# A change to a kernel

A Trainium2 kernel in raw Bass. Each change is traced through the code before it is run; then its result is given, and at the end why.

## The inputs

From the reference program:

~~~python
D_MODEL = 1024
BATCH = 1
SEQ = 1024
DEPTH = 2
CTX_LEN = 256
GRID_W = 64
MIX_W = D_MODEL
FOURIER_W = MIX_W // 4
FOURIER_GROUPS = 4
FOURIER_GD = FOURIER_W // FOURIER_GROUPS
POOL_W = MIX_W // 4
POOL_WINDOWS = (2, 4, 8, 16)
POOL_GD = POOL_W // len(POOL_WINDOWS)
ATTN_W = MIX_W - FOURIER_W - POOL_W
QK_DIM = 64
V_DIM = 2 * QK_DIM
N_HEADS = ATTN_W // V_DIM
QK_W = N_HEADS * 2 * QK_DIM
Q_BLOCK = 128
ROPE_THETA = 10000.0
EPS = 1e-6
A_OFF = 0
B_OFF = A_OFF + FOURIER_W
Q_OFF = B_OFF + POOL_W
K_OFF = Q_OFF + QK_W
V_OFF = K_OFF + QK_W
G_OFF = V_OFF + ATTN_W
IN_W = G_OFF + MIX_W
DEPTH_2 = 1
CHUNK = 64
SUB = 16
N_SUB = CHUNK // SUB
A_HEADS = 8
A_DK = 128
A_KEY = A_HEADS * A_DK
A_DV = D_MODEL // A_HEADS
B_HEADS = 4
B_KEY = D_MODEL // 2
B_DK = B_KEY // B_HEADS
B_DV = D_MODEL // B_HEADS
B_RANK = 16
B_GATE_NORM = 16.0
C_HEADS = 8
C_DK = 128
C_KEY = C_HEADS * C_DK
C_DV = D_MODEL // C_HEADS
C_CONV = 4
C_QKV = 2 * C_KEY + D_MODEL
D_FF = 4 * D_MODEL
def setup_inputs(seed=0):
    out = dict(first_inputs(seed))
    for name, value in second_inputs(seed + 1).items():
        if name != "x":
            out[name + "_2"] = value
    return out
def setup_inputs(seed=0):
    import zlib
    import numpy as np
    out = dict(_drawn_inputs(seed))
    spreads = {}
    factors = {'qk_norm_g': 8.0, 'lam_vecs': 2.81, 'subln_g': 3.789}
    for name, (base, spread) in spreads.items():
        noise = np.random.default_rng([zlib.crc32(name.encode()), seed]).standard_normal(out[name].shape)
        drawn = base * np.exp(spread * noise) if base else spread * noise
        out[name] = jnp.asarray(drawn.astype(out[name].dtype))
    for name, factor in factors.items():
        out[name] = (out[name] * factor).astype(out[name].dtype)
    return out
~~~

## The kernel

This version passes the check below. Parts that the changes do not touch are left out, as marked.

~~~python
from contextlib import ExitStack, contextmanager
import math
import concourse.bass as bass
import concourse.mybir as mybir
F32 = mybir.dt.float32
F32R = mybir.dt.float32r
ALU = mybir.AluOpType
ACT = mybir.ActivationFunctionType
AX = mybir.AxisListType
P = 128
D = 1024
KD = D // P
SEQ, CTX = 1024, 256
# ... lines 14 to 23 left out
A_HEADS, B_HEADS, C_HEADS = 8, 4, 8
FF = 4096
CK = 128
NCK = SEQ // CK
LEVELS = 7
# ... lines 29 to 41 left out
    before = nc.snapshot_sems()
# ... lines 43 to 45 left out
def modulations(C):
    nc, ins = C.nc, C.ins
    NCH = 3 * D // CH
    NB = 4
    N = DEPTH * NCH
    with ExitStack() as st:
        sb = lambda n, s: st.enter_context(nc.sbuf_tensor(f"m_{n}", s, F32))
        sem = lambda n: nc.alloc_semaphore(f"m_{n}")
        cT = sb("cT", [P, KD, 2])
        sc = sb("sc", [P, KD, 2])
# ... lines 56 to 63 left out
        ps = st.enter_context(nc.psum_tensor("m_ps", [P, NB, CH], F32))
# ... lines 65 to 82 left out
        chunk = lambda n: (n // NCH, slice(n % NCH * CH, (n % NCH + 1) * CH))
# ... lines 84 to 196 left out
def norm_project(C, tag, x_in, norms, segs, gains=(), next_loads=None):
    nc, ins = C.nc, C.ins
# ... lines 199 to 201 left out
    with ExitStack() as st:
        sb = lambda n, s, dt=F32: st.enter_context(nc.sbuf_tensor(f"{tag}_{n}", s, dt))
# ... lines 204 to 215 left out
        ps = st.enter_context(nc.psum_tensor(f"{tag}_ps", [P, NB, CH], F32))
# ... lines 217 to 256 left out
        def _(pe):
# ... lines 258 to 278 left out
            def first_chunk():
                s = plan[0]
                turn(0)
                ahead = 1
# ... lines 283 to 346 left out
        def _(act):
# ... lines 348 to 361 left out
            def shape(i):
# ... lines 363 to 366 left out
                for k in range(KH):
                    e = act.activation(full[:, i % 2, k, :], pt[:, k, :], ACT.Identity,
                                       bias=C.shift[:, r, k:k + 1], scale=C.scale[:, r, k:k + 1])
# ... lines 370 to 515 left out
def seven_products(C, x_in, first, groups, gains):
    nc, ins = C.nc, C.ins
    NB, SG, XB = 8, 4, 4
    KH = KD // 2
    NOPS, UN = 7, 14
    PAD, JOBS = 16, 3 * C_HEADS
# ... lines 522 to 524 left out
    with ExitStack() as st:
        sb = lambda n, s, dt=F32, k=st: k.enter_context(nc.sbuf_tensor(f"p2_{n}", s, dt))
# ... lines 527 to 547 left out
        rows = sb("rows", [P, PAD + SEQ])
# ... lines 549 to 554 left out
        ps = st.enter_context(nc.psum_tensor("p2_ps", [P, NB, CH], F32))
# ... lines 556 to 628 left out
        def _(sp):
# ... lines 630 to 678 left out
            def load_rows(n):
                if n % C_HEADS == 0:
                    for b in range(SG):
                        sp.wait_ge(s_st[b], 16 * ((PLAIN + 16 * (conv_q[n // C_HEADS] + 1)) // SG))
                if n == 0:
                    sp.wait_ge(s_nl, 1)
                    sp.wait_ge(s_n, 2)
                else:
                    sp.wait_ge(s_cv, n)
                r = groups[conv_q[n // C_HEADS]]["out"]
                sp.dma_start(rows[:, PAD:], r[n % C_HEADS * P:(n % C_HEADS + 1) * P, :]).then_inc(s_rl, 16)
# ... lines 690 to 719 left out
        def _(pe):
# ... lines 721 to 734 left out
            def first_chunk():
                turn(0)
                ahead = 1
# ... lines 738 to 790 left out
            for q in range(NQ):
                token = groups[q]["kind"] == "token"
                for i in range(NOPS):
# ... lines 794 to 796 left out
                    bank = 4 * ((NOPS * q + i) % 2)
# ... lines 798 to 947 left out
        def _(dve):
# ... lines 949 to 979 left out
            def sum_lo(n, b, src):
                dve.wait_ge(s_sh, n)
                dve.tensor_tensor(xl[b][:], src, xh[b][:], ALU.subtract).then_inc(s_sl, 1)
            def unit_lo(g):
# ... lines 984 to 987 left out
                dve.tensor_tensor(tl[:, g % 2], (R11, T, R21, R12, R22, R11, R21)[i][:, 2 * u:2 * u + 2], th[:, g % 2], ALU.subtract).then_inc(s_lo, 1)
            def T1(q):
                for b in range(2):
                    dve.wait_ge(s_R[b], 16 * (q + 1))
                dve.tensor_tensor(R12, R12, R11, ALU.subtract).then_inc(s_T1, 1)
            def T2(q):
                dve.wait_ge(s_R[3], 16 * (q + 1))
                dve.drain()
                dve.tensor_tensor(T[:], R22, R12, ALU.subtract).then_inc(s_T2, 1)
            def T3(q):
                dve.drain()
                dve.tensor_tensor(R11, T[:], R11, ALU.subtract).then_inc(s_T3, 1)
            def T4(q):
                dve.drain()
                dve.tensor_tensor(R21, R21, T[:], ALU.subtract).then_inc(s_T4, 1)
# ... lines 1003 to 1039 left out
            dve.tensor_tensor(narrow_lo[:], narrow[:], narrow_hi[:], ALU.subtract).then_inc(s_nl, 1)
# ... lines 1041 to 1072 left out
def prepare_space(C, l):
    nc, ins = C.nc, C.ins
# ... lines 1075 to 1088 left out
        sb = lambda n, s: st.enter_context(nc.sbuf_tensor(f"f{l}_{n}", s, F32))
# ... lines 1090 to 1105 left out
    def first_columns(sp):
# ... lines 1107 to 1109 left out
        sp.dma_start(gq[:].rearrange("p a b -> p (a b)"),
                     ins["qk_norm_g"][l].rearrange("a b -> (a b)").partition_broadcast(P)).then_inc(F.s_rope, 16)
# ... lines 1112 to 1123 left out
def prepare(C, l, F):
    nc, ins = C.nc, C.ins
# ... lines 1126 to 1128 left out
    with ExitStack() as st:
# ... lines 1130 to 1133 left out
        ps = st.enter_context(nc.psum_tensor(f"f{l}_ps", [P, 8, CH], F32))
        py = lambda d: ps[:, d % 2, :]
# ... lines 1136 to 1163 left out
        s_st = sem("rows_stored")
# ... lines 1165 to 1168 left out
        at = {t: i for i, t in enumerate(outs)}
        turned = [4, 5, 6, 7]
# ... lines 1171 to 1173 left out
        def _(sp):
# ... lines 1175 to 1187 left out
            sp.dma_start(psc[:].rearrange("p a b -> p (a b)"), ins["pool_scale"][l].partition_broadcast(P)).then_inc(s_tab, 16)
# ... lines 1189 to 1198 left out
        def _(pe):
# ... lines 1200 to 1254 left out
            def branch_out(t):
# ... lines 1256 to 1260 left out
                if t in turned:
                    pe.wait_ge(s_rc, turned.index(t) + 1)
# ... lines 1263 to 1314 left out
        def _(act):
# ... lines 1316 to 1339 left out
            def take_turned(t):
                act.wait_ge(s_r, turned.index(t) + 1)
# ... lines 1342 to 1404 left out
        def _(dve):
# ... lines 1406 to 1412 left out
            def rope_tables():
                dve.wait_ge(s_rope, 80)
                halves = lambda ap: ap.rearrange("p t (a h n) -> p t a h n", a=2, h=2)
# ... lines 1416 to 1421 left out
            def normed(n):
# ... lines 1423 to 1429 left out
                dve.tensor_tensor(out, raw[:, n % NR, a:z].rearrange("p (g n) -> p g n", n=QK),
                                  rs[:, b, a // QK:z // QK].unsqueeze(2).to_broadcast([P, ng, QK]), ALU.mult).then_inc(s_free, 1)
# ... lines 1432 to 1458 left out
def attention_out(C, l, x_in, x_out):
    nc, ins = C.nc, C.ins
# ... lines 1461 to 1464 left out
    with ExitStack() as st:
        sb = lambda n, s, dt=F32: st.enter_context(nc.sbuf_tensor(f"a{l}_{n}", s, dt))
# ... lines 1467 to 1490 left out
        ps = st.enter_context(nc.psum_tensor(f"a{l}_ps", [P, 8, CH], F32))
# ... lines 1492 to 1511 left out
        s_t = sem("turned")
# ... lines 1513 to 1527 left out
        ring_T, ring_y, at = [0] * U, [0] * tiles, 0
# ... lines 1529 to 1539 left out
        def _(sp):
# ... lines 1541 to 1555 left out
            sp.dma_start(sub[:], ins["subln_g"][l].partition_broadcast(P)).then_inc(s_sub, 16)
# ... lines 1557 to 1563 left out
            sp.dma_start(gate[:], C.gate_dram[l][0].partition_broadcast(P)).then_inc(s_gate, 16)
            for t in range(tiles):
# ... lines 1566 to 1568 left out
                if t == NT - 1 and tiles > NT:
                    sp.dma_start(gate[:], C.gate_dram[l][1].partition_broadcast(P)).then_inc(s_gate, 16)
# ... lines 1571 to 1575 left out
        def _(pe):
# ... lines 1577 to 1600 left out
            def turn_probs(n, q):
# ... lines 1602 to 1606 left out
                turned = h == 2 and t >= 1
# ... lines 1608 to 1664 left out
        def _(act):
            def exps(n):
# ... lines 1667 to 1714 left out
        def _(dve):
# ... lines 1716 to 1793 left out
            def split_w(k):
                dve.wait_ge(s_wh, k + 1)
                dve.tensor_tensor(wl[:, k, :], g[:, k % 2, :], wh[:, k, :], ALU.subtract).then_inc(s_wl, 1)
            def split_y(t):
                for r in range(2):
                    dve.wait_ge(s_tc, ring_y[t] + r + 1)
                    two = (slice(None), t % 2, slice(4 * r, 4 * r + 4))
                    dve.tensor_tensor(yTl[two], tp(r).rearrange("p (a b) -> p a b", b=P), yTh[two], ALU.subtract).then_inc(s_yl, 1)
# ... lines 1802 to 1828 left out
def small_projections(C):
    nc, ins = C.nc, C.ins
    BH = B_HEADS
    with ExitStack() as st:
        sb = lambda n, s: st.enter_context(nc.sbuf_tensor(f"s_{n}", s, F32))
# ... lines 1834 to 1856 left out
        def _(act):
            for h in range(2):
                for c in range(0, BH, 2):
                    act.wait_ge(s_g, BH * h + c + 1)
                    act.activation(C.gk[:, c, h * CH:(h + 1) * CH], pg[:, c, :], ACT.Identity, bias=C.bg[:, c:c + 1]).then_inc(s_gA, 1)
# ... lines 1862 to 1870 left out
def gated_linear(C):
    nc, ins = C.nc, C.ins
    H = A_HEADS + B_HEADS
# ... lines 1874 to 1876 left out
    TC = 64
# ... lines 1878 to 1885 left out
    at = lambda m: (m // NP, m % NP)
    half_of = lambda m: m // HP
    in_loads = [16 * (n // 3 + 1) + 16 * sum(1 for j in range(n % 3, n + 1, 3) if not first(j)) for n in range(H)]
    with ExitStack() as st:
        sb = lambda n, s, dt=F32: st.enter_context(nc.sbuf_tensor(f"g_{n}", s, dt))
# ... lines 1891 to 1906 left out
        S = sb("S", [P, SR, VB])
# ... lines 1908 to 1950 left out
        for kind, i in ([("t", 0)] + [("x", p) for p in range(4)] + [("t", 1)] + [("x", p) for p in range(4, 8)]):
# ... lines 1952 to 1966 left out
        def _(sp):
# ... lines 1968 to 1997 left out
            sp.dma_start(masks[:], ins["t_levels64"]).then_inc(s_tab, 16)
# ... lines 1999 to 2015 left out
        def _(act):
            def log_term(n, step):
# ... lines 2018 to 2027 left out
                else:
                    act.drain()
                    act.activation(x, x, ACT.Ln, bias=1.0).then_inc(s_ln, 1)
            def queries_keys(n):
                b = n % 3
                if first(n):
                    act.wait_ge(s_kz, n + 1)
                    act.activation(k[:, b], k[:, b], ACT.Exp).then_inc(s_qk, 1)
# ... lines 2036 to 2042 left out
            def exps(p):
# ... lines 2044 to 2048 left out
                act.activation(X[:, hf % RING, :, j * P:(j + 1) * P].rearrange("p l (c t) -> p l c t", t=TC),
                               px[:, u % 2].rearrange("p c (l t) -> p l c t", t=TC), ACT.Exp,
                               scale=1.0 if first(n) else 1.0 / 16.0).then_inc(s_Et, 1)
# ... lines 2052 to 2108 left out
        def _(dve):
            dve.memset(none[:], 0.0).then_inc(s_zero, 1)
            def log_decay(n):
                x, zs = lt[:, n % 2], z[:, n % 2] if first(n) else C.gk[:, n - A_HEADS]
                dve.wait_ge(s_ln, n + 1)
                dve.scalar_tensor_tensor(x, zs, 0.0, x, ALU.min, ALU.subtract).then_inc(s_lt, 1)
            def key_logits(n):
# ... lines 2116 to 2118 left out
                dve.tensor_tensor(k[:, n % 3], lt[:, n % 2], z[:, n % 2], ALU.subtract).then_inc(s_kz, 1)
            def decay_rest(n):
                u = t_slot[n]
                dve.wait_ge(s_Et, u + 1)
                dve.tensor_tensor(ltL[:, n % 2].rearrange("p a b -> p (a b)"), px[:, u % 2].rearrange("p a b -> p (a b)"),
                                  ltT[:, n % 2].rearrange("p a b -> p (a b)"), ALU.subtract).then_inc(s_lo, 1)
# ... lines 2125 to 2212 left out
        def _(pe):
# ... lines 2214 to 2253 left out
            def turn_k(m):
# ... lines 2255 to 2261 left out
                pe.transpose(pkd, X[:, hf % RING, LV + 1, j * P:(j + 1) * P], C.ident[:]).then_inc(s_kT, 1)
# ... lines 2263 to 2316 left out
def gated_delta(C):
    nc, ins = C.nc, C.ins
    H = C_HEADS
    NX = 2 * LEVELS - 1
    NS = NCK - 1
    TC = CK // 2
    halves = [slice(d * TC, (d + 1) * TC) for d in range(2)]
    with ExitStack() as st:
        sb = lambda n, s: st.enter_context(nc.sbuf_tensor(f"d_{n}", s, F32))
# ... lines 2326 to 2331 stand in the diff
        gl = sb("gl", [P, NCK, H])
        gg = sb("gg", [P, H, NCK])
        sc = sb("sc", [P, 5, H, NCK])
        cv = sb("cv", [P, 2, 3, SEQ])
        sq = sb("sq", [P, 2, NCK, CK])
        qk = sb("qk", [P, 2, NCK, CK])
        ss = sb("ss", [P, 2, NCK])
        rs = sb("rs", [P, 2, NCK])
        qkT = sb("qkT", [P, 2, NCK, CK])
        vb = sb("vb", [P, 3, NCK, CK])
        kb = sb("kb", [P, 2, NCK, CK])
        kd = sb("kd", [P, 3, NCK, CK])
        DT = sb("DT", [P, 2, NCK, CK])
        DB = sb("DB", [P, NCK, CK])
        eb = sb("eb", [P, 2, NCK, CK])
        MT = sb("MT", [P, NCK, CK])
        QKT = sb("QKT", [P, 2, NCK, CK])
        er = sb("er", [P, 2, NCK, CK])
        XY = sb("XY", [P, 2, NCK, TC])
        Y = sb("Y", [P, 2, NCK, CK])
        Pm = sb("Pm", [P, NCK, TC])
        wT = sb("wT", [P, NCK, CK])
        vn = sb("vn", [P, 2, CK])
        S = sb("S", [P, 2, CK])
        o = sb("o", [P, 2, NCK, CK])
        so = sb("so", [P, 2, NCK])
# ... lines 2358 to 2364 stand in the diff
                 "v_new", "v_new_taken", "o", "o_taken", "o_rs", "o_normed", "S", "S_ready")
        s = {n: sem(n) for n in names}
        s_st = [sem(f"head_stored{b}") for b in range(2)]
# ... lines 2368 to 2370 left out
        bank2 = lambda b: ps[:, b:b + 2, :].rearrange("p b (c t) -> p (b c) t", t=CK)
        chunk = lambda bank, c: ps[:, bank + c // 4, (c % 4) * CK:(c % 4 + 1) * CK]
        by_t = lambda ap: ap.rearrange("p (c t) -> p c t", t=TC)
        blocks = by_t(ps[:, 4, :])
        small = lambda hf, n: by_t(ps[:, hf, n * 4 * TC:(n + 1) * 4 * TC])
        eye = turned[:, LEVELS - 1]
        over_t = lambda col: col.unsqueeze(2).to_broadcast([P, NCK, CK])
        over_c = lambda mat: mat.unsqueeze(1).to_broadcast([P, NCK, CK])
        @block.sync
# ... lines 2380 to 2385 stand in the diff
                if h >= 2:
                    sp.wait_ge(s["tokens"], 3 * (h - 1))
                for q in range(3):
                    r0 = T_C + q * D + h * P
                    sp.dma_start(cv[:, h % 2, q], C.pt_dram[r0:r0 + P, :]).then_inc(s_cv[h % 2], 16)
# ... lines 2391 to 2402 stand in the diff
                stores(h)
            for b in range(2):
# ... lines 2405 to 2411 stand in the diff
                act.activation(ea[:], al[:, 0], ACT.Exp)
                act.activation(gl[:], gu[:], ACT.Abs)
                act.drain()
                act.activation(gl[:], gl[:], ACT.Exp, scale=-1.0)
                act.drain()
                act.activation(gl[:], gl[:], ACT.Ln, bias=1.0).then_inc(s["abs"], 1)
                act.wait_ge(s["exps"], 1)
                act.activation(sc[:, 1], sc[:, 1], ACT.Exp)
# ... lines 2420 to 2432 stand in the diff
                if step in (-2, -1):
                    q = step + 2
                    if g > 0 and q == 0:
# ... lines 2436 to 2438 left out
                    act.copy(qk[:, q], bank2(6)).then_inc(s["qk_taken"], 1)
# ... lines 2440 to 2444 left out
                elif step == 1:
# ... lines 2446 to 2448 left out
                    e.then_inc(s["v_beta"], 1)
# ... lines 2450 to 2457 left out
                elif step == 3:
# ... lines 2459 to 2461 left out
                    act.copy(qkT[:, 1], bank2(6)).then_inc(s["kT_taken"], 1)
                else:
# ... lines 2464 to 2466 left out
                    act.copy(qkT[:, 0], bank2(6)).then_inc(s["qT_taken"], 1)
# ... lines 2468 to 2472 left out
            def take_o(h, c):
# ... lines 2474 to 2478 left out
                act.copy(o[:, h % 2, c], ps[:, 3, 0:CK]).then_inc(s["o_taken"], 1)
# ... lines 2480 to 2488 left out
            for h in range(H + 1):
                ahead, further = h + 1 < H, h + 2 < H
                if h > 0:
                    take_o(h - 1, 0)
                if ahead:
# ... lines 2494 to 2496 left out
                if ahead:
                    tokens_step(h + 1, -1)
                    tokens_step(h + 1, 0)
                    tokens_step(h + 1, 1)
                if h > 0:
                    take_o(h - 1, 2)
# ... lines 2503 to 2509 stand in the diff
                    norm(h - 2)
                if ahead:
                    tokens_step(h + 1, 3)
                if h > 0:
                    take_o(h - 1, 5)
                if ahead:
# ... lines 2516 to 2519 left out
                if ahead:
# ... lines 2521 to 2523 left out
                if h < H:
                    act.wait_ge(s["w"], h + 1)
                    act.activation(wT[:], bank2(0), ACT.Copy, scale=-1.0).then_inc(s["w_taken"], 1)
            norm(H - 1)
        @block.gpsimd
# ... lines 2529 to 2535 stand in the diff
                    pool.wait_ge(s["qk_normed"], 2 * g)
                pool.tensor_tensor(flat(rs[:]), flat(ss[:]), C.n_eps[:, 0, :], ALU.add)
                pool.drain()
# ... lines 2539 to 2544 left out
            def causal_decay(g):
                pool.wait_ge(s["beta_taken"], g + 1)
                pool.tensor_tensor(DT[:, g % 2], DT[:, g % 2], over_c(causal[:]), ALU.mult).then_inc(s["causal"], 1)
            def decayed_queries(g):
# ... lines 2549 to 2558 stand in the diff
                    roots(h + 1)
                if h > 0:
# ... lines 2561 to 2567 stand in the diff
                dve.scalar_tensor_tensor(gl[:], gu[:], 0.0, gl[:], ALU.max, ALU.add)
                dve.drain()
                dve.tensor_scalar(gl[:], gl[:], -1.0, None, ALU.mult)
                dve.drain()
                dve.tensor_tensor(gg[:], gl[:].rearrange("p c h -> p h c"), ea[:].unsqueeze(2).to_broadcast([P, H, NCK]), ALU.mult).then_inc(s["gates"], 1)
            def cumulated():
                f = lambda ap: ap.rearrange("p h c -> p (h c)")
                dve.wait_ge(s["cumulated"], 1)
                dve.tensor_copy(f(sc[:, 0]), ps[:, 0, 0:H * NCK])
# ... lines 2577 to 2590 stand in the diff
            def normed(g):
                dve.wait_ge(s["rs"], g + 1)
                for q in (1, 0):
                    dve.tensor_tensor(qk[:, q], qk[:, q], over_t(rs[:, q]), ALU.mult).then_inc(s["qk_normed"], 1)
            def system(g):
                dve.wait_ge(s["kk"], 2 * g + 1)
                dve.drain()
                dve.tensor_tensor(MT[:], bank2(6), DB[:], ALU.mult).then_inc(s["MT"], 1)
            def query_parts(g):
                dve.wait_ge(s["kk"], 2 * g + 2)
                dve.wait_ge(s["causal"], g + 1)
                dve.tensor_tensor(QKT[:, g % 2], bank2(6), DT[:, g % 2], ALU.mult).then_inc(s["QKT"], 1)
            def first_level(h):
# ... lines 2604 to 2613 stand in the diff
                if lev < LEVELS - 1:
                    dve.tensor_tensor(Pm[:], blocks, turned[:, lev].unsqueeze(1).to_broadcast([P, NCK, TC]), ALU.mult).then_inc(s["P_taken"], 1)
                else:
# ... lines 2617 to 2623 stand in the diff
                        dve.tensor_tensor(x, x, ps[:, hf, :].rearrange("p (a n) -> p a n", a=2), ALU.subtract).then_inc(s["XY_ready"], 1)
                    elif lev == LEVELS - 2:
                        x = XY[halves[0], 0, four]
                        dve.tensor_tensor(x, x, small(hf, 0)[halves[0]], ALU.subtract)
                        for r in halves:
                            e = dve.tensor_tensor(Y[r, h % 2, four, r], XY[r, 1, four], small(hf, 1)[r], ALU.subtract)
                        e.then_inc(s["XY_ready"], 1)
                    else:
                        dve.tensor_copy(Y[halves[0], h % 2, four, halves[1]], small(hf, 0)[halves[0]]).then_inc(s["XY_ready"], 1)
            def take_v(h, c):
                dve.wait_ge(s["v_new"], NCK * h + c + 1)
                dve.tensor_copy(vn[:, c % 2], ps[:, 5, 0:CK]).then_inc(s["v_new_taken"], 1)
            def state(h, c):
                if c < NS:
                    dve.wait_ge(s["S"], NS * h + c + 1)
                    if c == 0:
                        dve.tensor_copy(S[:, 1], ps[:, 2, 0:CK]).then_inc(s["S_ready"], 1)
                    else:
                        dve.scalar_tensor_tensor(S[:, (c + 1) % 2], S[:, c % 2], sc[:, 1, h, c:c + 1], ps[:, 2, 0:CK],
                                                 ALU.mult, ALU.add).then_inc(s["S_ready"], 1)
# ... lines 2644 to 2649 stand in the diff
            system(0)
            for h in range(H + 1):
                ahead, further = h + 1 < H, h + 2 < H
                if h < H:
                    first_level(h)
                if h > 0:
# ... lines 2656 to 2666 stand in the diff
                    if h > 0:
                        take_v(h - 1, lev)
                    if ahead and lev == 3:
                        square_sums(h + 1)
                    if h < H:
                        updated(h, lev)
                    if h > 0:
                        state(h - 1, lev)
                    if ahead and lev == 4:
                        normed(h + 1)
                if h > 0:
                    take_v(h - 1, NS)
                if ahead:
# ... lines 2680 to 2686 stand in the diff
            def spread_rows(q, g, bank):
                for c in range(NCK):
                    mm = pe.matmul(chunk(bank, c), sc[:, q, g, c:c + 1].to_broadcast([P, P]), C.ident[:], start=True, stop=True)
# ... lines 2690 to 2709 stand in the diff
                    mm.then_inc(s["tokens"], 1)
                elif step < 5:
# ... lines 2712 to 2719 stand in the diff
                        mm = pe.transpose(chunk(6, c), qk[:, 4 - step, c], C.ident[:])
                    mm.then_inc(s["qkT"], 1)
                else:
                    if step == 5:
                        pe.wait_ge(s["qT_taken"], g + 1)
                    else:
                        pe.wait_ge(s["MT"], g + 1)
                    for c in range(NCK):
                        mm = pe.matmul(chunk(6, c), qkT[:, 1, c], qkT[:, 6 - step, c], start=True, stop=True)
                    mm.then_inc(s["kk"], 1)
            def first_level(h):
                pe.wait_ge(s["MT"], h + 1)
                if h == 0:
                    pe.wait_ge(s["eb_rows"], 2)
                for c in range(NCK):
# ... lines 2735 to 2748 stand in the diff
                    pe.wait_ge(s["XY_ready"], NX * h + (1 if lev == 1 else 2 * (lev - 2) + hf + 2))
                    for c in range(4 * hf, 4 * hf + 4):
                        if lev < LEVELS - 1:
                            for r in halves:
                                mm = pe.matmul(blocks[r, c], MT[r, c, r], XY[r, 0, c], start=True, stop=True)
                        else:
                            mm = pe.matmul(blocks[b, c], MT[a, c, b], XY[a, 0, c], start=True, stop=True)
                mm.then_inc(s["P"], 1)
# ... lines 2757 to 2762 stand in the diff
                            for r in halves:
                                pe.matmul(small(hf, 0)[r, c % 4], XY[r, 1, c], Pm[r, c], start=True, stop=True)
                            for r in halves:
                                mm = pe.matmul(small(hf, 1)[r, c % 4], Pm[r, c], XY[r, 1, c], start=True, stop=True)
                        else:
                            mm = pe.matmul(small(hf, 0)[a, c % 4], Pm[b, c], Y[b, h % 2, c, b], start=True, stop=True)
                    mm.then_inc(s["XY"], 1)
            def new_values(h, c):
                if c == 0:
                    pe.wait_ge(s["v_beta"], h + 1)
                mm = pe.matmul(ps[:, 5, 0:CK], Y[:, h % 2, c], vb[:, h % 3, c], start=True, stop=(c == 0))
                if c > 0:
                    if c == 1:
                        pe.wait_ge(s["w_taken"], h + 1)
# ... lines 2777 to 2779 left out
            def outputs(h, c):
                m = NCK * h + c
                if c == 0:
                    pe.wait_ge(s["qdec"], h + 1)
                    pe.wait_ge(s["QKT"], h + 1)
# ... lines 2785 to 2787 left out
                if c < NS:
                    pe.matmul(ps[:, 2, 0:CK], kd[:, h % 3, c], vn[:, c % 2], start=True, stop=True).then_inc(s["S"], 1)
                if m > 0:
                    pe.wait_ge(s["o_taken"], m)
                if c > 0:
                    pe.matmul(ps[:, 3, 0:CK], er[:, h % 2, c], S[:, c % 2], start=True, stop=False)
                pe.matmul(ps[:, 3, 0:CK], QKT[:, h % 2, c], vn[:, c % 2], start=(c == 0), stop=True).then_inc(s["o"], 1)
            for step in range(3):
# ... lines 2796 to 2801 stand in the diff
            tokens_step(0, 5)
            for h in range(H + 1):
                ahead, further = h + 1 < H, h + 2 < H
                if h < H:
                    first_level(h)
# ... lines 2807 to 2818 stand in the diff
                    if h > 0:
                        new_values(h - 1, lev)
                    if ahead and lev == 1:
# ... lines 2822 to 2829 stand in the diff
                        tokens_step(h + 1, 4)
                    if h < H:
                        level_updates(h, lev)
                    if h > 0:
                        outputs(h - 1, lev)
                    if ahead and lev == 1:
# ... lines 2836 to 2838 left out
                if ahead:
# ... lines 2840 to 2842 left out
                if h < H:
                    pe.wait_ge(s["XY_ready"], NX * (h + 1))
# ... lines 2845 to 2848 left out
def closing(C, out):
    nc, ins = C.nc, C.ins
# ... lines 2851 to 2855 left out
    NOPS, UN, ADDS = 7, 14, 28
# ... lines 2857 to 2867 left out
    with ExitStack() as st:
# ... lines 2869 to 2897 left out
        ps = st.enter_context(nc.psum_tensor("z_ps", [P, 8, CH], F32))
# ... lines 2899 to 2955 left out
        s_out = sem("rows_stored")
# ... lines 2957 to 2963 left out
        two = lambda x, u: x[:, 2 * u:2 * u + 2]
# ... lines 2965 to 2970 left out
        def _(sp):
            def load(t):
                rows, b = slice(t * P, (t + 1) * P), t % 2
                for j in range(NJ):
                    sp.dma_start(g(b, j), C.pn_dram[rows, br[j]:br[j] + D]).then_inc(s_in[j][b], 16)
                    sp.dma_start(mg(b, j), C.pn_dram[rows, N_M + j * D:N_M + (j + 1) * D]).then_inc(s_in[j][b], 16)
                    sp.dma_start(o(b, j), C.o_dram[j][rows, :]).then_inc(s_in[j][b], 16)
# ... lines 2978 to 3006 left out
            sp.dma_start(ypost[:], ins["ln_mix_post_2"][0].partition_broadcast(P)).then_inc(s_post, 16)
# ... lines 3008 to 3061 left out
            def load_rows(t):
                for r in (t, t + 1):
                    sp.dma_start(xrow(r), xm_dram[r * P:(r + 1) * P, :]).then_inc(s_xr, 16)
# ... lines 3065 to 3076 left out
            sp.dma_start(post, ins["ln_mlp_post_2"][0].partition_broadcast(P)).then_inc(s_fp, 16)
# ... lines 3078 to 3082 left out
        def _(pe):
# ... lines 3084 to 3116 left out
            def triples(n, u, j, cols):
                x = XS[n % NOPS]
                m = 2 * n + u
                for k in range(2):
                    kk = 2 * u + k
                    if n < NP:
                        pairs = ((w_hi(m)[:, k, cols], xh[x][:, kk, :]), (w_lo(m)[:, k, cols], xh[x][:, kk, :]), (w_hi(m)[:, k, cols], xl[x][:, kk, :]))
                    else:
                        v = m - UP
                        pairs = ((h_hi(v)[:, k, cols], w_hi(m)[:, k, :]), (h_hi(v)[:, k, cols], w_lo(m)[:, k, :]), (h_lo(v)[:, k, cols], w_hi(m)[:, k, :]))
# ... lines 3127 to 3170 left out
        def _(act):
# ... lines 3172 to 3182 left out
            def norm_rows(t):
# ... lines 3184 to 3188 left out
                act.activation(xs[:], xr[:, t % 2, :], ACT.Copy, scale=nms[:, t % 2, 1:2]).then_inc(s_nx, 1)
# ... lines 3190 to 3221 left out
            def relu(q, i, j):
                act.wait_ge(s_C, ADDS * q + added[i] + (2 * j if i == 5 else j) + 1)
                act.activation(stg[:, j, :], stg[:, j, :], ACT.Relu).then_inc(s_r, 1)
            def row_sums(t, half, rows):
                act.activation(waste, rows[:, t % HT, :], ACT.Square, accum_out=ms[:, t, half:half + 1]).then_inc(s_sq, 1)
# ... lines 3227 to 3327 left out
        def _(dve):
# ... lines 3329 to 3350 left out
            def x_lo(n, b, src):
                dve.wait_ge(s_xh, n)
                dve.tensor_tensor(xl[b][:], src[:], xh[b][:], ALU.subtract).then_inc(s_xl, 1)
# ... lines 3354 to 3362 left out
            def unit_lo(n):
# ... lines 3364 to 3366 left out
                dve.tensor_tensor(w_lo(n), source(n), w_hi(n), ALU.subtract).then_inc(s_lo, 1)
                if n >= UP:
                    v = n - UP
                    dve.wait_ge(s_hh, v + 1)
                    dve.tensor_tensor(h_lo(v), hidden(v), h_hi(v), ALU.subtract).then_inc(s_hl, 1)
            def T1(q):
                for b in range(2):
                    dve.wait_ge(s_R[b], 16 * (q + 1))
                dve.tensor_tensor(R12, R12, R11, ALU.subtract).then_inc(s_T1, 1)
            def T2(q):
                dve.wait_ge(s_R[3], 16 * (q + 1))
                dve.drain()
                dve.tensor_tensor(T[:], R22, R12, ALU.subtract).then_inc(s_T2, 1)
            def T3(q):
                dve.drain()
                dve.tensor_tensor(R11, T[:], R11, ALU.subtract).then_inc(s_T3, 1)
            def T4(q):
                dve.wait_ge(s_R[2], 16 * (q + 1))
                dve.drain()
                dve.tensor_tensor(R21, R21, T[:], ALU.subtract).then_inc(s_T4, 1)
# ... lines 3387 to 3402 left out
            def hidden_sums(n):
# ... lines 3404 to 3407 left out
                if f < NQ and k in (9, 10):
# ... lines 3409 to 3413 left out
                    else:
                        dve.tensor_tensor(H21[:], H11[:], H21[:], ALU.subtract).then_inc(s_S3, 1)
                if f < NQ and k == (13 if f == 0 else 11):
                    dve.drain()
                    dve.tensor_tensor(H11[:], HS[:], H11[:], ALU.subtract).then_inc(s_S2, 1)
                if n == UP or (0 < f < NQ and k == 13):
                    dve.drain()
                    dve.tensor_tensor(H12[:], H12[:], H11[:], ALU.subtract).then_inc(s_S4, 1)
# ... lines 3422 to 3537 left out
            for t in range(HT):
                final(HT + t, t, c11, p3)
def second_block(C, out, x_in):
# ... lines 3541 to 3546 stand in the diff
        sb = lambda n, shape, dt=F32, k=s2: k.enter_context(nc.sbuf_tensor(n, shape, dt))
        C.ab = sb("ab2", [P, NT, 2 * C_HEADS])
        C.sums = sb("sums", [P, 8 + 4 * NT])
        s4 = s2.enter_context(ExitStack())
        spare = sb("spare", [P, KD * D], F32, s4)
        C.gk = spare[:, 0:B_HEADS * SEQ].rearrange("p (h t) -> p h t", h=B_HEADS)
        C.normed = spare[:, B_HEADS * SEQ:].rearrange("p (b c n) -> p b c n", b=2, c=NCK)
        C.w_out = spare[:].rearrange("p (k n) -> p k n", k=KD)
# ... lines 3555 to 3576 left out
def tables():
# ... lines 3578 to 3600 left out
        for kind, (r, c) in enumerate(((0, 0), (1, 1), (3, 3), (0, 1), (1, 0))):
# ... lines 3602 to 3614 left out
    decay = np.zeros((tc, 8, tc))
# ... lines 3616 to 3631 left out
    C = Shared()
    C.nc, C.ins = nc, ins
    C.x_dram = [nc.dram_tensor(f"x{l}_dram", (SEQ + CTX, D), F32, kind="Internal").ap() for l in range(DEPTH)]
# ... lines 3635 to 3639 left out
    C.p_dram = nc.dram_tensor("p_dram", (SEQ + CTX, INW), F32, kind="Internal").ap()
    with ExitStack() as st:
        sb = lambda n, s, k=st: k.enter_context(nc.sbuf_tensor(n, s, F32))
        C.ident = sb("ident", [P, P])
        C.minus_half = sb("minus_half", [P, 16])
        C.n_eps = sb("n_eps", [P, len(NORMED), 16])
        C.ones = sb("ones", [P, P])
        C.shifts = [sb(f"shift{l}", [P, 2, KD]) for l in range(DEPTH)]
        C.scales = [sb(f"scale{l}", [P, 2, KD]) for l in range(DEPTH)]
        C.neglams = [sb(f"neglam{l}", [P, 16])[:, 0:1] for l in range(DEPTH)]
        C.zero_shift = sb("zero_shift", [P, 2, KD])
        C.mix_scale = sb("mix_scale", [P, 2, KD])
        C.mlp_scale = sb("mlp_scale", [P, 2, KD])
        C.bg = sb("bg", [P, 16])
        C.wg = sb("wg", [RANK, B_HEADS * P])
        C.cw = sb("cw", [P, 4, 3, C_HEADS])
        C.mix_dram = nc.dram_tensor("mix_dram", (SEQ + CTX, 2 * FW), F32, kind="Internal").ap()
        C.gate_dram = [nc.dram_tensor(f"gate{l}_dram", (2, D), F32, kind="Internal").ap() for l in range(DEPTH)]
# ... lines 3658 to 3691 left out
    ins = {n: nc.dram_tensor(n, a.shape, F32, kind="ExternalInput").ap() for n, a in arrays.items()}
# ... lines 3693 to 3696 left out
~~~

## The check

Each version is built for the chip and then run in the instruction-level simulator with its race detector on. The run must end, and the outputs must be finite and agree with the reference within bounds. A version can fail by a data race, a semaphore race, a deadlock, NaN or inf, wrong values, a read of memory that it has not written, or a refusal by the build. The simulator fills memory that was never written with NaN and refuses most reads of bytes that still belong to an earlier tile.

## Change 1, to the kernel above

~~~diff
--- before.py
+++ after.py
@@ -2326,6 +2326,10 @@
         sem = lambda n: nc.alloc_semaphore(f"d_{n}")
         causal = sb("causal", [P, CK])
         turned = sb("turned", [P, LEVELS, TC])
+        pairs = sb("pairs", [P, TC])
+        scT = sb("scT", [H * NCK, 2, CK])
+        b_row = sb("b_row", [P, NCK, CK])
+        beta_row = sb("beta_row", [P, NCK, CK])
         al = sb("al", [P, 2, H])
         ea = sb("ea", [P, H])
         gu = sb("gu", [P, NCK, H])
@@ -2358,7 +2362,7 @@
         ro = sb("ro", [P, 2, NCK])
         junk = sb("junk", [P, 2, CK])
         ps = st.enter_context(nc.psum_tensor("d_ps", [P, 8, CH], F32))
-        names = ("tables", "u", "abs", "gates", "cumulated", "exps", "scalars", "scalars_final", "b_rows", "decay", "eb_rows", "causal",
+        names = ("tables", "u", "abs", "gates", "cumulated", "exps", "scalars", "scalars_final", "b_rows", "rows_turned", "rows_taken", "rows_stored", "b_row_loaded", "beta_row_loaded", "turned", "decay", "eb_rows", "causal",
                  "tokens", "qk_taken", "qk_squared", "v_beta", "sums", "rs", "qk_normed", "kparts",
                  "beta_rows", "beta_taken", "qkT", "kT_taken", "qT_taken", "kk", "MT", "QKT", "qdec",
                  "XY", "XY_ready", "P", "P_taken", "w", "w_taken",
@@ -2380,6 +2384,7 @@
         def _(sp):
             sp.dma_start(causal[:], ins["t_causal"]).then_inc(s["tables"], 16)
             sp.dma_start(turned[:], ins["t_levels64_t"]).then_inc(s["tables"], 16)
+            sp.dma_start(pairs[:], ins["t_levels64"][:, 0, :]).then_inc(s["tables"], 16)
             sp.dma_start(al[:, 0], ins["gdn_a_log_2"][0].partition_broadcast(P)).then_inc(s["tables"], 16)
             sp.dma_start(al[:, 1], ins["gdn_dt_bias_2"][0].partition_broadcast(P)).then_inc(s["tables"], 16)
             def load(h):
@@ -2391,12 +2396,28 @@
             def stores(h):
                 sp.wait_ge(s["o_normed"], h + 1)
                 sp.dma_start(C.o_dram[2][:, h * CK:(h + 1) * CK].rearrange("(c p) n -> p c n", p=P), o[:, h % 2]).then_inc(s_st[h % 2], 16)
+            def load_rows(g):
+                flat_row = lambda q: C.row_dram[q, g * NCK:(g + 1) * NCK, :].rearrange("c t -> (c t)").partition_broadcast(P).rearrange("p (c t) -> p c t", t=CK)
+                if g > 1:
+                    sp.wait_ge(s["beta_taken"], g)
+                sp.dma_start(beta_row[:], flat_row(1)).then_inc(s["beta_row_loaded"], 16)
+                if g + 1 < H:
+                    if g > 1:
+                        sp.wait_ge(s["eb_rows"], g + 1)
+                    sp.dma_start(b_row[:], C.row_dram[0, (g + 1) * NCK:(g + 2) * NCK, :].rearrange("c t -> (c t)").partition_broadcast(P)
+                                 .rearrange("p (c t) -> p c t", t=CK)).then_inc(s["b_row_loaded"], 16)
             load(0)
             load(1)
+            sp.wait_ge(s["rows_taken"], 1)
+            sp.dma_start(C.row_dram.rearrange("q n t -> n q t"), scT[:]).then_inc(s["rows_stored"], 16)
+            sp.wait_ge(s["rows_stored"], 16)
+            load_rows(1)
             sp.dma_start(C.w_out[:], ins["w_out_2"][0].rearrange("(k p) n -> p k n", p=P)).then_inc(C.s_w_out, 16)
             for h in range(H):
                 if h + 2 < H:
                     load(h + 2)
+                if h + 2 < H:
+                    load_rows(h + 2)
                 if h >= 2:
                     stores(h - 2)
             for h in range(H - 2, H):
@@ -2405,7 +2426,7 @@
                 sp.wait_ge(s_st[b], 16 * (H // 2))
         @block.scalar
         def _(act):
-            act.wait_ge(s["tables"], 64)
+            act.wait_ge(s["tables"], 80)
             def gates():
                 act.wait_ge(s["u"], 1)
                 act.activation(sc[:, 3].rearrange("p h c -> p c h"), C.ab[:, :, H:2 * H], ACT.Sigmoid)
@@ -2420,13 +2441,15 @@
                 act.activation(sc[:, 2], sc[:, 2], ACT.Exp)
                 act.activation(sc[:, 4], sc[:, 0], ACT.Exp).then_inc(s["scalars"], 1)
             def rows(g, bank):
-                act.wait_ge(s["b_rows"], g + 1)
-                if g > 1:
+                if g < 2:
+                    act.wait_ge(s["b_rows"], g + 1)
+                else:
+                    act.wait_ge(s["b_row_loaded"], 16 * (g - 1))
                     act.wait_ge(s["QKT"], g - 1)
                     act.wait_ge(s["qdec"], g - 1)
                 for c in range(NCK):
-                    act.activation(DT[:, g % 2, c], chunk(bank, c), ACT.Relu, bias=sc[:, 0, g, c:c + 1], scale=-1.0)
-                act.activation(eb[:, g % 2], bank2(bank), ACT.Exp).then_inc(s["eb_rows"], 1)
+                    act.activation(DT[:, g % 2, c], chunk(bank, c) if g < 2 else b_row[:, c], ACT.Relu, bias=sc[:, 0, g, c:c + 1], scale=-1.0)
+                act.activation(eb[:, g % 2], bank2(bank) if g < 2 else b_row[:], ACT.Exp).then_inc(s["eb_rows"], 1)
                 act.drain()
                 act.activation(DT[:, g % 2], DT[:, g % 2], ACT.Exp, scale=-1.0).then_inc(s["decay"], 1)
             def tokens_step(g, step):
@@ -2503,7 +2526,7 @@
                 if h > 0:
                     take_o(h - 1, 3)
                 if further:
-                    rows(h + 2, 6)
+                    rows(h + 2, None)
                 if h > 0:
                     take_o(h - 1, 4)
                 if h > 1:
@@ -2529,7 +2552,7 @@
         def _(pool):
             pool.memset(Y[halves[1], :, :, halves[0]], 0.0)
             pool.drain()
-            pool.wait_ge(s["tables"], 64)
+            pool.wait_ge(s["tables"], 80)
             def roots(g):
                 pool.wait_ge(s["sums"], g + 1)
                 if g > 0:
@@ -2549,10 +2572,20 @@
                 pool.wait_ge(s["eb_rows"], g + 1)
                 pool.wait_ge(s["qT_taken"], g + 1)
                 pool.tensor_tensor(er[:, g % 2], eb[:, g % 2], qkT[:, 0], ALU.mult).then_inc(s["qdec"], 1)
+            def first_turned(h):
+                pool.wait_ge(s["MT"], h + 1)
+                if h > 0:
+                    pool.wait_ge(s["XY_ready"], NX * h)
+                for r in halves:
+                    pool.drain()
+                    pool.tensor_tensor(XY[r, 1], MT[r, :, r], pairs[r].unsqueeze(1).to_broadcast([TC, NCK, TC]), ALU.mult)
+                pool.drain()
+                pool.tensor_tensor(XY[:, 1], eye.unsqueeze(1).to_broadcast([P, NCK, TC]), XY[:, 1], ALU.subtract).then_inc(s["turned"], 1)
             roots(0)
             causal_decay(0)
             for h in range(H + 1):
                 if h < H:
+                    first_turned(h)
                     decayed_queries(h)
                 if h + 1 < H:
                     causal_decay(h + 1)
@@ -2561,7 +2594,7 @@
                     output_roots(h - 1)
         @block.vector
         def _(dve):
-            dve.wait_ge(s["tables"], 64)
+            dve.wait_ge(s["tables"], 80)
             dve.tensor_tensor(gu[:], C.ab[:, :, 0:H], al[:, 1].unsqueeze(1).to_broadcast([P, NCK, H]), ALU.add).then_inc(s["u"], 1)
             def gates():
                 dve.wait_ge(s["abs"], 1)
@@ -2577,14 +2610,20 @@
                 dve.tensor_copy(f(sc[:, 1]), ps[:, 1, 0:H * NCK])
                 dve.drain()
                 dve.tensor_tensor(sc[:, 2], sc[:, 1], sc[:, 0], ALU.subtract).then_inc(s["exps"], 1)
+            def take_rows():
+                dve.wait_ge(s["rows_turned"], 1)
+                dve.tensor_copy(scT[:], ps[0:H * NCK, 5, 0:2 * CK].rearrange("p (q t) -> p q t", t=CK)).then_inc(s["rows_taken"], 1)
             def scalars():
                 dve.wait_ge(s["scalars"], 1)
                 dve.tensor_tensor(sc[:, 4], sc[:, 4], sc[:, 3], ALU.mult).then_inc(s["scalars_final"], 1)
                 dve.drain()
             def beta_products(g, bank):
-                dve.wait_ge(s["beta_rows"], g + 1)
+                if g == 0:
+                    dve.wait_ge(s["beta_rows"], 1)
+                else:
+                    dve.wait_ge(s["beta_row_loaded"], 16 * g)
                 dve.wait_ge(s["decay"], g + 1)
-                dve.tensor_tensor(DB[:], DT[:, g % 2], bank2(bank), ALU.mult).then_inc(s["beta_taken"], 1)
+                dve.tensor_tensor(DB[:], DT[:, g % 2], bank2(bank) if g == 0 else beta_row[:], ALU.mult).then_inc(s["beta_taken"], 1)
             def square_sums(g):
                 dve.wait_ge(s["qk_squared"], g + 1)
                 dve.tensor_reduce(ss[:], sq[:], AX.X, ALU.add).then_inc(s["sums"], 1)
@@ -2604,10 +2643,7 @@
                 dve.wait_ge(s["P"], LEVELS * h + 1)
                 dve.tensor_tensor(Pm[:], blocks, turned[:, 0].unsqueeze(1).to_broadcast([P, NCK, TC]), ALU.mult).then_inc(s["P_taken"], 1)
                 dve.drain()
-                dve.tensor_tensor(XY[:, 0], eye.unsqueeze(1).to_broadcast([P, NCK, TC]), Pm[:], ALU.subtract)
-            def first_turned(h):
-                dve.wait_ge(s["XY"], NX * h + 1)
-                dve.tensor_tensor(XY[:, 1], eye.unsqueeze(1).to_broadcast([P, NCK, TC]), by_t(ps[:, 0, :]), ALU.subtract).then_inc(s["XY_ready"], 1)
+                dve.tensor_tensor(XY[:, 0], eye.unsqueeze(1).to_broadcast([P, NCK, TC]), Pm[:], ALU.subtract).then_inc(s["XY_ready"], 1)
             def masked(h, lev):
                 dve.drain()
                 dve.wait_ge(s["P"], LEVELS * h + lev + 1)
@@ -2617,7 +2653,7 @@
                     dve.tensor_scalar(Pm[halves[1]], blocks[halves[1]], -1.0, None, ALU.mult).then_inc(s["P_taken"], 1)
             def updated(h, lev):
                 for hf in range(2):
-                    dve.wait_ge(s["XY"], NX * h + 2 * (lev - 1) + hf + 2)
+                    dve.wait_ge(s["XY"], (NX - 1) * h + 2 * (lev - 1) + hf + 1)
                     four = slice(4 * hf, 4 * hf + 4)
                     if lev < LEVELS - 2:
                         x = XY[:, :, four].rearrange("p a c t -> p a (c t)")
@@ -2644,6 +2680,7 @@
             gates()
             cumulated()
             scalars()
+            take_rows()
             square_sums(0)
             normed(0)
             beta_products(0, 2)
@@ -2656,11 +2693,10 @@
                     take_v(h - 1, 0)
                 if h < H:
                     query_parts(h)
-                    first_turned(h)
                 if h > 0:
                     state(h - 1, 0)
                 if ahead:
-                    beta_products(h + 1, 6)
+                    beta_products(h + 1, None)
                 for lev in range(1, LEVELS):
                     if h < H:
                         masked(h, lev)
@@ -2680,7 +2716,7 @@
                     system(h + 1)
         @block.tensor
         def _(pe):
-            pe.wait_ge(s["tables"], 64)
+            pe.wait_ge(s["tables"], 80)
             pe.wait_ge(s["gates"], 1)
             pe.matmul(ps[:, 0, 0:H * NCK], causal[:], gg[:].rearrange("p h c -> p (h c)"), start=True, stop=True)
             pe.matmul(ps[:, 1, 0:H * NCK], C.ones[:], gg[:].rearrange("p h c -> p (h c)"), start=True, stop=True).then_inc(s["cumulated"], 1)
@@ -2690,20 +2726,20 @@
                 return mm
             def rows(g, bank):
                 pe.wait_ge(s["exps"], 1)
-                if g > 1:
-                    pe.wait_ge(s["v_beta"], g)
                 spread_rows(0, g, bank).then_inc(s["b_rows"], 1)
             def beta_rows(g, bank):
                 pe.wait_ge(s["scalars"], 1)
-                if g > 0:
-                    pe.wait_ge(s["QKT"], g)
                 spread_rows(3, g, bank).then_inc(s["beta_rows"], 1)
+            def turn_scalars():
+                for n, q in enumerate((0, 3)):
+                    mm = pe.transpose(ps[0:H * NCK, 5, n * CK:(n + 1) * CK], sc[:, q].rearrange("p h c -> p (h c)"), C.ident[:])
+                mm.then_inc(s["rows_turned"], 1)
             def tokens_step(g, step):
                 if step < 3:
                     if step > 0:
                         pe.wait_ge(s["qk_taken"], 2 * g + step)
                     elif g > 0:
-                        pe.wait_ge(s["beta_taken"], g + 1)
+                        pe.wait_ge(s["QKT"], g)
                     pe.wait_ge(s_cv[g % 2], 48 * (g // 2 + 1))
                     for c in range(NCK):
                         mm = pe.transpose(chunk(6, c), cv[:, g % 2, step, c * CK:(c + 1) * CK], C.ident[:])
@@ -2712,8 +2748,6 @@
                     pe.wait_ge(s["qk_normed"], 2 * g + step - 2)
                     if step == 3:
                         pe.wait_ge(s["v_beta"], g + 1)
-                        if g + 1 < H and g > 0:
-                            pe.wait_ge(s["eb_rows"], g + 2)
                     else:
                         pe.wait_ge(s["kT_taken"], g + 1)
                     for c in range(NCK):
@@ -2735,14 +2769,6 @@
                     for r in halves:
                         mm = pe.matmul(blocks[r, c], MT[r, c, r], C.ident[r, r], start=True, stop=True)
                 mm.then_inc(s["P"], 1)
-            def first_turned(h):
-                pe.wait_ge(s["P_taken"], LEVELS * h + 1)
-                if h > 0:
-                    pe.wait_ge(s["w_taken"], h)
-                for c in range(NCK):
-                    for r in halves:
-                        mm = pe.matmul(by_t(ps[:, 0, :])[r, c], Pm[r, c], C.ident[r, r], start=True, stop=True)
-                mm.then_inc(s["XY"], 1)
             def level_products(h, lev):
                 a, b = halves
                 for hf in range(2):
@@ -2757,6 +2783,10 @@
             def level_updates(h, lev):
                 a, b = halves
                 pe.wait_ge(s["P_taken"], LEVELS * h + lev + 1)
+                if lev == 1:
+                    pe.wait_ge(s["turned"], h + 1)
+                    if h > 0:
+                        pe.wait_ge(s["w_taken"], h)
                 for hf in range(2):
                     for c in range(4 * hf, 4 * hf + 4):
                         if lev < LEVELS - 1:
@@ -2796,6 +2826,7 @@
                 tokens_step(0, step)
             rows(0, 0)
             beta_rows(0, 2)
+            turn_scalars()
             for step in (3, 4):
                 tokens_step(0, step)
             rows(1, 4)
@@ -2807,12 +2838,8 @@
                     tokens_step(h, 6)
                 if h > 0:
                     new_values(h - 1, 0)
-                if h < H:
-                    first_turned(h)
                 if h > 0:
                     outputs(h - 1, 0)
-                if ahead:
-                    beta_rows(h + 1, 6)
                 for lev in range(1, LEVELS):
                     if h < H:
                         level_products(h, lev)
@@ -2822,8 +2849,6 @@
                         tokens_step(h + 1, 0)
                     elif ahead and lev == 2:
                         tokens_step(h + 1, 2)
-                    elif further and lev == 3:
-                        rows(h + 2, 6)
                     elif ahead and lev == 5:
                         tokens_step(h + 1, 3)
                     elif ahead and lev == 6:
@@ -3541,6 +3566,7 @@
     nc, ins = C.nc, C.ins
     C.pt_dram = nc.dram_tensor("pt_dram", (T_C + 3 * D, SEQ), F32, kind="Internal").ap()
     C.pn_dram = nc.dram_tensor("pn_dram", (SEQ, N_M + 3 * D), F32, kind="Internal").ap()
+    C.row_dram = nc.dram_tensor("row_dram", (2, C_HEADS * NCK, CK), F32, kind="Internal").ap()
     C.low_dram = nc.dram_tensor("low_dram", (2 * RANK, SEQ), F32, kind="Internal").ap()
     C.o_dram = [nc.dram_tensor(f"o{b}_dram", (SEQ, D), F32, kind="Internal").ap() for b in "abc"]
     with ExitStack() as s2:
~~~

### Trace

Step 1, inventory.
- gated_delta tensors: `pairs`, `scT`, `b_row`, `beta_row`. New semaphores: `rows_turned`, `rows_taken`, `rows_stored`, `b_row_loaded`, `beta_row_loaded`, `turned`.
- SP: a fifth table DMA (80), the `scT` store to `row_dram`, and `load_rows(1..7)`.
- ACT: `rows(g)` reads `b_row` for g >= 2.
- Pool: new `first_turned` writes `XY[:,1]`.
- DVE: `take_rows`; `beta_products` from `beta_row` for g >= 1; `first_turned` removed; the `XY` count changes.
- PE: `turn_scalars` in bank 5; late `rows`, `beta_rows` and `first_turned` removed; waits in `tokens_step` and `level_updates` changed.
- second_block: `row_dram`.

Step 2, table count. SP issues causal, turned, pairs and al twice: 5*16 = 80. ACT, Pool, DVE and PE all wait 80, so the full count covers every load.

Step 3, space. New bytes per partition: 256 + 1024 + 4096 + 4096 = 9472. The printed large tensors of this block sum to about 151.5 KB, small ones about 6.4 KB, `spare` is 32768, and visible constants are about 5 KB. That gives about 205.1 KB against roughly 212.9 KB usable in the Trainium skill's SBUF page. A few outer lines are left out; the visible margin is over 7 KB.

Step 4, `turn_scalars`. `sc[:, q]` is [128, 64], so each transpose gives [64, 128] in `ps[0:64, 5, n*128:...]`, 1 KiB for both. `sc[:,0]` is covered by `exps` and `sc[:,3]` by `scalars`, both waited earlier on PE. DVE copies to `scT` [64, 2, 128]. Does `rows(1, 4)`, which writes banks 4 and 5, overrun this copy? It waits only `exps`. But PE first runs `tokens_step(0, 3)`, waiting `qk_normed` >= 1. DVE increments that in `normed(0)`, after `take_rows` in its strict FIFO. The copy has been read by then.

Step 5, startup deadlock? DVE blocks in `take_rows` on PE. PE needs `qk_taken` 1 and 2 for its token steps, `exps` and `scalars`. DVE has issued `exps` and `scalars_final` already, and ACT's copies need nothing later from DVE in the visible lines. No cycle appears.

Step 6, row contents. The store maps row n = h*8+c, plane q, time t. A load takes rows 8g..8g+7 flattened to 1024 and broadcast. The old `spread_rows` product gave `sc[t]` in column t on every partition: the same layout. Loads follow `sp.wait_ge(s["rows_stored"], 16)`, the completion semaphore the DMA page requires.

Step 7, loaded-row counts. `load_rows(1)` makes beta 16 and b 16 (head 2). `beta_products(1)` waits 16; `rows(2)` waits 16*(2-1) = 16. `load_rows(2)` waits `beta_taken` 2, meaning head 1 was read, then `eb_rows` 3, meaning `rows(2)` has read `b_row`. Middle, g=4: beta waits `beta_taken` 4 (head 3 done), and the b row (head 5) waits `eb_rows` 5 (head 4 done). Last, g=7: beta only, after `beta_taken` 7; `beta_products(7)` waits 112, and `rows(7)` waits 96 from `load_rows(6)`. The previous load is always waited before another is issued, so increments never mix.

Step 8, SP stall. At SP h=2, `load(4)` precedes `load_rows(4)`, which needs DVE and ACT in their iteration 2, before `stores(0)`. `norm(0)` follows `rows(4)` on ACT, and no input of `rows(4)` comes from that store. `load(5)` is needed only in PE iteration 4. SP h=5 waits only `beta_taken` 7 from iteration 5. This progresses.

Step 9, banks 6 and 7. Removed waits: QKT in `beta_rows`, `beta_taken` at token step 0, `v_beta` in `rows`, `eb_rows` at step 3. With the row products gone, the prior reader before `tokens_step(g,0)` is `query_parts(g-1)`, the g-th `QKT`; the new wait is exactly `QKT` g. Before step 3 the last occupant is v, read by ACT, and `v_beta` g+1 remains. For g=1 and g=7 the same numbers hold.

Step 10, ACT overwriting `DT` and `eb`. `rows(g)` keeps `QKT` g-1 and `qdec` g-1, which finish the readers of head g-2. Only the PSUM arrival wait went, replaced by the load wait.

Step 11, Pool arithmetic. `blocks` was MT transposed, `Pm` its product with `turned[:,0]`, and the old `XY[:,1]` was eye minus `Pm` transposed. The new one is eye minus MT times `pairs`, level 0 of `t_levels64`. That is equal if this table is the transpose of `t_levels64_t`; the names agree, while the defining lines are left out. Operands are SBUF only, [64, 8, 64] per half, legal for Pool. Drains separate the half products from the final subtraction.

Step 12, `XY[:,1]` hazards. For h > 0 Pool waits `XY_ready` 13h, the end of head h-1. PE's last reads of that half were at level 5, and DVE waited their `XY`. Readers now: PE level 1 waits `turned` h+1; DVE `updated(h,1)` waits PE's following `XY`. DVE overwrites MT in `system(h+1)` after that chain, so Pool's MT read is covered too.

Step 13, counts. `XY` per head is now 6*2 = 12 = NX-1. Level 1 hf 0 waits 12h+1; level 6 hf 1 waits 12h+12. `XY_ready` per head stays 1+12 = 13, its first now from `first_level`. PE level 1 waits 13h+1, after both the bank 4 read and the `XY[:,0]` write. `P_taken` is unchanged.

Step 14, banks 0 and 1. The removed PE `first_turned` held `w_taken` h; it moved to level 1 of `level_updates`, now the first writer. For h=0, ACT's read of `rows(0,0)` is ordered by `eb_rows` 2 in PE `first_level`.

Step 15, Pool order. `first_turned(h+1)` sits behind `output_roots(h-1)`. Does that need something after level 1 of iteration h+1? It needs outputs of head h-1, which PE produces in iteration h; the exact sum lines are left out. `first_turned(h)` before `decayed_queries(h)` needs only `system(h)`, from DVE iteration h-1. No cycle is visible.

Step 16, weighing. No fault follows from the printed lines. The riskiest new access is Pool's write of `XY[:,1]`, closed by `pool.wait_ge(s["XY_ready"], NX * h)` and PE's `pe.wait_ge(s["turned"], h + 1)`. Residual risks are the unseen contents of `t_levels64` and unseen outer allocations. The forecast is a pass.

Verdict before the run: it passes the check (chance of passing: 84 in 100).

### Result

The version passed the check. It also gave the right result on a Trainium2 chip.

## Why change 1 passed

A near version failed with a data race:

~~~text
RaceCondition: Serialization hazard (Pool instruction with Q7 core 4 reading SBUF partitions 64-79 then Pool instruction with Q7 core 0 reading SBUF partitions 64-79): the earlier instruction is Pool instruction #628 and engine Pool is only synchronized with Pool instructions through #627 when the current instruction issues; two Q7 cores both reading, or both writing, the same 16 SBUF partitions at the same time can corrupt data and hang the Pool engine (seen on trn2 hardware). Make the Pool engine wait for the earlier instruction's completion before it issues the current one.
Earlier instruction:
[cut]
~~~

From that version to this one:

~~~diff
--- before.py
+++ after.py
@@ -2578,4 +2578,5 @@
                     pool.wait_ge(s["XY_ready"], NX * h)
                 for r in halves:
+                    pool.drain()
                     pool.tensor_tensor(XY[r, 1], MT[r, :, r], pairs[r].unsqueeze(1).to_broadcast([TC, NCK, TC]), ALU.mult)
                 pool.drain()
~~~

The place most likely to break is Pool's new half-width work in `first_turned`. `XY[r, 1]` with `r = halves[1]` starts at partition 64, and the Q7 cores are counted from an operand's start partition, so Q7 core 0 serves 64-79 there. A Pool instruction starting at partition 0 over all 128 partitions gives 64-79 to core 4.

The near version's message names that pair of cores, both reading 64-79, with Pool synchronized only through #627 and not #628. The text of #628 is cut. For h = 0 it is likely the `tensor_tensor` of `causal_decay(0)`, queued just before. `pool.wait_ge(s["MT"], h + 1)` does not cover it: `system(0)` waits `kk` and not `causal`.

The differing line is `pool.drain()` inside `for r in halves:`. On its first trip it makes Pool finish the full-width instruction before either half starts. The two halves read disjoint partitions of `MT` and `pairs`. The later, already present `pool.drain()` separates them from the full-width subtraction.

The deciding rule comes from the message: two Q7 cores must not both read, or both write, the same 16 partitions at once. A skill page adds that consecutive Pool instructions are no barrier between cores, and another that drain waits for the engine to go idle. Before the change VectorE made the masked product and the subtraction and TensorE the transpose, so Pool had no such pair here.

The trace in hindsight. The forecast was right, but the riskiest place was closed only in part. Step 11 saw the right lines, "Drains separate the half products from the final subtraction", without asking what the drain before the first half holds back, or which core serves partition 64.

Step 8 is false in "SP h=5 waits only `beta_taken` 7". That trip also has `load(7)` waiting `tokens` 18 and `stores(3)` waiting `o_normed` 4. Its conclusion stands. Step 15 is false in saying that `first_turned(h)` "needs only `system(h)`": for h > 0 it also waits `XY_ready` 13h, as step 12 says. DVE gives that count in iteration h-1 before `system(h)`, so the order still holds.

The ring counts (16, 96, 112) and the `XY` counts (12h+1 to 12h+12) recount correctly. Steps 3, 11 and 15 rested on left-out lines. The pass settles the space, the `pairs` contents as far as the compared outputs go, and the Pool order.

To carry over. When work moves to Pool with operands starting at partition 64, count the Q7 cores from that start and check that Pool has waited for, or drained, every earlier Pool instruction in which another core reads the same 16 partitions that the new one reads, or writes the same 16 that it writes. Look at the instruction queued before the new block as well as inside it.
